# A change to a kernel

A Trainium2 kernel in Tile. Each change is traced through the code before it is run; then its result is given, and at the end why.

## The inputs

From the reference program:

~~~python
D_MODEL = 1024
BATCH = 1
SEQ = 512
DEPTH = 1
N_META = 16
GDN_HEADS = 8
GDN_DK = 128
GDN_DV = 128
CONV_WIDTH = 4
CHUNK = 64
ATT_HEADS = 8
ATT_KV_HEADS = 2
ATT_HD = 128
ATT_GROUP = ATT_HEADS // ATT_KV_HEADS
IDX_HEADS = 8
IDX_HD = 64
TOPK_MAX = 256
Q_BLOCK = 128
ROPE_THETA = 10000.0
D_FF = 4 * D_MODEL
EPS = 1e-6
GDN_QK_W = GDN_HEADS * GDN_DK
GDN_V_W = GDN_HEADS * GDN_DV
ATT_Q_W = ATT_HEADS * ATT_HD
ATT_KV_W = ATT_KV_HEADS * ATT_HD
SPLITS = (GDN_QK_W, GDN_QK_W, GDN_V_W, GDN_V_W, GDN_HEADS, GDN_HEADS,
          ATT_Q_W, ATT_KV_W, ATT_KV_W, IDX_HEADS * IDX_HD, IDX_HD, IDX_HEADS,
          D_MODEL, D_MODEL)
N_IN = sum(SPLITS)
kernel_name = "hybrid_gdn_dsa_gated_block"
_drawn_inputs = setup_inputs
def setup_inputs(seed: int = 0) -> dict:
    key = jax.random.key(seed)
    ks = jax.random.split(key, 20)
    f32 = jnp.float32
    def nrm(k, shape, scale):
        return jax.random.normal(k, shape, f32) * scale
    def gain(k, shape):
        return 1.0 + 0.02 * jax.random.normal(k, shape, f32)
    dt = jnp.exp(jax.random.uniform(ks[5], (DEPTH, GDN_HEADS), f32, math.log(1e-3), math.log(1e-1)))
    return {
        "x": jax.random.normal(ks[0], (BATCH, SEQ, D_MODEL), f32),
        "meta_tokens": nrm(ks[1], (N_META, D_MODEL), 1.0),
        "pre_mix_norm": gain(ks[2], (DEPTH, D_MODEL)),
        "w_in": nrm(ks[3], (DEPTH, D_MODEL, N_IN), D_MODEL ** -0.5),
        "conv_w": nrm(ks[4], (DEPTH, CONV_WIDTH, 2 * GDN_QK_W + GDN_V_W), CONV_WIDTH ** -0.5),
        "a_log": jnp.log(jax.random.uniform(ks[6], (DEPTH, GDN_HEADS), f32, 1.0, 16.0)),
        "dt_bias": jnp.log(jnp.expm1(dt)),
        "gdn_norm": gain(ks[7], (DEPTH, GDN_DV)),
        "w_branch_gdn": nrm(ks[8], (DEPTH, GDN_V_W, D_MODEL), GDN_V_W ** -0.5),
        "w_branch_dsa": nrm(ks[9], (DEPTH, ATT_Q_W, D_MODEL), ATT_Q_W ** -0.5),
        "w_out": nrm(ks[10], (DEPTH, D_MODEL, D_MODEL), D_MODEL ** -0.5),
        "post_mix_norm": gain(ks[11], (DEPTH, D_MODEL)),
        "pre_mlp_norm": gain(ks[12], (DEPTH, D_MODEL)),
        "w_up": nrm(ks[13], (DEPTH, D_MODEL, D_FF), D_MODEL ** -0.5),
        "w_down": nrm(ks[14], (DEPTH, D_FF, D_MODEL), D_FF ** -0.5),
        "post_mlp_norm": gain(ks[15], (DEPTH, D_MODEL)),
    }
def setup_inputs(seed=0):
    import zlib
    import numpy as np
    out = dict(_drawn_inputs(seed))
    spreads = {}
    factors = {'gdn_norm': 3.797, 'post_mix_norm': 3.79, 'pre_mlp_norm': 13.824, 'post_mlp_norm': 17.705}
    for name, (base, spread) in spreads.items():
        noise = np.random.default_rng([zlib.crc32(name.encode()), seed]).standard_normal(out[name].shape)
        drawn = base * np.exp(spread * noise) if base else spread * noise
        out[name] = __import__('jax').numpy.asarray(drawn.astype(out[name].dtype))
    for name, factor in factors.items():
        out[name] = (out[name] * factor).astype(out[name].dtype)
    return out
~~~

## The kernel

This version passes the check below. Parts that the changes do not touch are left out, as marked.

~~~python
import math
from contextlib import ExitStack
import numpy as np
import concourse.bass as bass
import concourse.tile as tile
from concourse import mybir
from concourse._compat import with_exitstack
F32 = mybir.dt.float32
F32R = mybir.dt.float32r
I32 = mybir.dt.int32
AF = mybir.ActivationFunctionType
ALU = mybir.AluOpType
AX = mybir.AxisListType
PSUM = bass.MemoryType.PSUM
DRAM = bass.MemoryType.DRAM
P = 128
D = 1024
KT = D // P
NM = 16
L = 512
T = NM + L
HT = T // 2
NH = 8
NT = L // P
DFF = 4096
EPS = 1e-6
BIG = 1e30
TOPK = 128
IDX_H = 8
IDX_D = 64
S4 = {"a": 4 * T, "b": 4 * L}
@with_exitstack
def hybrid_block(ctx: ExitStack, tc: tile.TileContext, io: dict):
    nc = tc.nc
    V, S, G, TE = nc.vector, nc.scalar, nc.gpsimd, nc.tensor
    def pool(name, bufs=1, stack=ctx, **kw):
        return stack.enter_context(tc.tile_pool(name=name, bufs=bufs, **kw))
    def f(ap):
        return ap.bitcast(F32)
    cst = pool("cst")
    wp = pool("wp")
    wk = pool("wk")
    pp = pool("pp", bufs=3, space=PSUM)
    sp = pool("sp", bufs=5, space=PSUM)
    dr = pool("dr", space=DRAM)
    gctx = ExitStack()
    slots = pool("slots", stack=gctx)
    nctx = ExitStack()
    npool = pool("npool", stack=nctx, side="right")
    def ptile(name, p=None):
        return (p or pp).tile([P, 512], F32, tag="ps", name=name)
    def stile(name):
        return ptile(name, sp)
    def const(name, shape, dt=F32, tag=None):
        return cst.tile(shape, dt, tag=tag or name, name=name)
# ... lines 56 to 58 left out
    tri1 = wk.tile([P, 2, P], F32, tag="tb", name="tri1", bufs=2)
# ... lines 60 to 64 left out
    S.activation(const("act", [P, 1]), one, AF.Square)
    gT = const("gT", [P, KT])
    nc.sync.dma_start(gT, io["preT"])
    convw = const("convw", [P, 24, 4])
    nc.gpsimd.dma_start(convw, io["convT"])
# ... lines 70 to 73 left out
    def wload(src, n, name, spare=False):
        raw = wp.tile([P, 1024], F32, tag="raw", name=f"raw_{name}", bufs=2)
        nc.sync.dma_start(raw[:, :n], src)
        if spare:
            hi = wk.tile([P, 1024], F32R, tag="tb", name=f"hi_{name}", bufs=2)
            lo = cst.tile([P, 1024], F32R, tag="st", name=f"lo_{name}", bufs=2)
        else:
            hi, lo = (wp.tile([P, 1024], F32R, tag="hl", name=f"{x}_{name}", bufs=5) for x in ("hi", "lo"))
        S.copy(hi[:, :n], raw[:, :n])
        V.tensor_tensor(lo[:, :n], raw[:, :n], f(hi[:, :n]), ALU.subtract)
        return hi, lo
    def rsqrt(out, a, shape, tag):
        p, n = shape
        y, t, h = (wk.tile([P, 40], F32, tag=f"rs_{x}", name=f"{x}_{tag}")[:p, :n] for x in "yth")
# ... lines 88 to 92 left out
                V.scalar_tensor_tensor(t, y, y, h, ALU.mult, ALU.mult)
            else:
                V.tensor_tensor(t, y, y, ALU.mult)
                V.tensor_tensor(t, t, h, ALU.mult)
            V.scalar_tensor_tensor(out if it == 2 else y, t, 1.5, y, ALU.add, ALU.mult)
    def negabs(out, a):
        V.tensor_scalar(out.bitcast(I32), a.bitcast(I32), -(2**31), None, ALU.bitwise_or)
    def tokcols(t):
        return (0, NM) if t == 0 else (NM + (t - 1) * P, P)
    nhi = npool.tile([P, KT, T], F32R, name="nhi")
    nlo = npool.tile([P, KT, T], F32R, name="nlo")
    rb = const("rb", [P, T])
    sqs = wk.tile([P, T], F32, tag="ca", name="sqs", bufs=2)
    xr = slots.tile([P, KT, T], F32, tag="s1", name="xr")
    sq = [slots.tile([P, 4096], F32, tag=("s5", "s6")[x], name=f"sq{x}")[:, : 4 * T].rearrange("p (k t) -> p k t", t=T) for x in range(2)]
    for k in range(KT):
        nc.sync.dma_start(xr[:, k, :], io["hT"][:, k, :])
        if k == 0:
            w_misc = wload(io["w_misc"], 8 * 88, "misc")
        S.activation(nhi[:, k, :], xr[:, k, :], AF.Copy, scale=gT[:, k : k + 1])
        V.scalar_tensor_tensor(nlo[:, k, :], xr[:, k, :], gT[:, k : k + 1], f(nhi[:, k, :]), ALU.mult, ALU.subtract)
        if k in (0, 2, 4):
            G.tensor_tensor(sq[k // 4][:, k % 4, :], xr[:, k, :], xr[:, k, :], ALU.mult)
        else:
            S.activation(sq[k // 4][:, k % 4, :], xr[:, k, :], AF.Square)
        if k:
            V.tensor_tensor(sqs, sqs if k > 1 else sq[0][:, 0, :], sq[k // 4][:, k % 4, :], ALU.add)
    def token_scales():
        ssn = stile("ssn")
        rn_a = const("rn_a", [P, 5])
        rn = const("rn", [P, 5])
        V.memset(rn_a, 1.0)
        for t in range(5):
            c, n = tokcols(t)
            TE.matmul(ssn[:n, t : t + 1], sqs[:, c : c + n], one, start=True, stop=True)
        V.tensor_scalar(rn_a[:, 1:5], ssn[:, 1:5], 1.0 / D, EPS, ALU.mult, ALU.add)
        V.tensor_scalar(rn_a[:NM, 0:1], ssn[:NM, 0:1], 1.0 / D, EPS, ALU.mult, ALU.add)
        rsqrt(rn, rn_a, (P, 5), "n")
        def rows():
            pb, pc = stile("pb"), stile("pc")
            for t in range(5):
                c, n = tokcols(t)
                dg = wk.tile([P, P], F32, tag="cb", name=f"dg{t}", bufs=2)
                V.tensor_scalar(dg[:n, :n], ident[:n, :n], rn[:n, t : t + 1], None, ALU.mult)
                if t:
                    TE.matmul(pb[:, c - NM : c - NM + n], ones, dg, start=True, stop=True)
                else:
                    TE.matmul(pc[:, :n], ones[:n, :], dg[:n, :n], start=True, stop=True)
            S.copy(rb[:, :NM], pc[:, :NM])
            S.copy(rb[:, NM:], pb)
        return rn, rows
    marks, todo = [], []
    def later(keep=0, part=None):
        while len(todo) > keep:
            if part is None:
                todo.pop(0)()
            else:
                with tc.issue_after(marks[part].ins):
                    todo.pop(0)()
    def proj_a(w, name, moving=None, m=P, full=True):
        hi, lo = w
        mh, ml, base = moving if moving is not None else (nhi, nlo, 0 if full else NM)
        marks.clear()
        parts = [(ptile(f"pa_{name}_{i}"), c, HT) for i, c in enumerate((0, HT))] if full else [(ptile(f"pa_{name}"), 0, L)]
        for pt, c, n in parts:
            for k in range(KT):
                ws, ms = slice(k * m, (k + 1) * m), slice(base + c, base + c + n)
                TE.matmul(pt[:m, :n], hi[:, ws], mh[:, k, ms], start=(k == 0), stop=False)
                TE.matmul(pt[:m, :n], hi[:, ws], ml[:, k, ms], start=False, stop=False)
                mark = TE.matmul(pt[:m, :n], lo[:, ws], mh[:, k, ms], start=False, stop=(k == KT - 1))
                if k == KT - 1:
                    marks.append(mark)
        return parts
    misc = const("misc", [96, T])
    G.memset(misc[64:96, :], 0.0)
    for pt, c, n in proj_a(w_misc, "misc", m=88):
        S.copy(misc[:88, c : c + n], pt[:88, :n])
    scp = stile("scp")
    for t in range(1, 5):
        c, n = tokcols(t)
        TE.transpose(scp[:, (t - 1) * 32 : t * 32], misc[64:96, c : c + n], ident[64:96, 64:96])
    TE.transpose(scp[:NM, 128:160], misc[64:96, 0:NM], ident[64:96, 64:96])
    sc = const("sc", [P, 5, 32])
    G.memset(sc[:, 0, :], 0.0)
    rn, scale_rows = token_scales()
    rn3 = rn.rearrange("p (a o) -> p a o", o=1)
    V.tensor_tensor(sc[:, 1:5, :], scp[:, 0:128].rearrange("p (a b) -> p a b", b=32), rn3[:, 1:5].to_broadcast([P, 4, 32]), ALU.mult)
    V.tensor_scalar(sc[:NM, 0, :], scp[:NM, 128:160], rn[:NM, 0:1], None, ALU.mult)
    scale_rows()
    def small(name, n=5):
        return const(name, [P, n, NH])
    beta, gg, t1, t2, t3 = (small(x) for x in ("beta", "gg", "t1", "t2", "t3"))
    S.activation(t1, sc[:, :, 0:8], AF.Tanh, scale=0.5)
# ... lines 186 to 196 left out
    V.scalar_tensor_tensor(t3, t3, 1.0, t1, ALU.add, ALU.mult)
    V.tensor_scalar(gg, gg, 0.0, None, ALU.max)
    V.scalar_tensor_tensor(gg, t3, 2.0, gg, ALU.mult, ALU.add)
    ea = const("ea", [P, NH])
# ... lines 201 to 215 left out
    S.activation(egl, gl, AF.Exp)
    V.tensor_tensor(kts, gl, gc, ALU.subtract)
    last_exp = S.activation(kts, kts, AF.Exp)
    gtp = stile("gtp")
    TE.transpose(gtp[:32, 0:P], gc[:, 1:5, :].rearrange("p a b -> p (a b)"), ident)
    TE.transpose(gtp[:NH, P : P + NM], gc[:NM, 0, :], ident[:NM, :NM])
    gts = wk.tile([32, P + NM], F32, tag="cb", name="gts", bufs=2)
    V.tensor_copy(gts[:, 0:P], gtp[:32, 0:P])
    V.tensor_copy(gts[:NH, P : P + NM], gtp[:NH, P : P + NM])
    gcd = dr.tile([32, P], F32, name="gcd")
    gcdm = dr.tile([NH, NM], F32, name="gcdm")
    G.dma_start(gcd, gts[:, 0:P])
    G.dma_start(gcdm, gts[:NH, P : P + NM])
    E = slots.tile([P, 32, P], F32, tag="s2", name="E")
    for h in range(NH):
        G.dma_start(E[:, 4 * h : 4 * h + 4, :], gcd.rearrange("(o j h) c -> h o j c", o=1, h=NH)[h].broadcast_to([P, NT, P]))
    zsp = cst.tile([P, 1024], F32, tag="st", name="zsp", bufs=2)[:NM]
    Em, Lmm = (zsp[:, o : o + P].rearrange("p (h s) -> p h s", s=NM) for o in (768, 896))
    G.dma_start(Em, gcdm.rearrange("(o a) b -> o a b", o=1).broadcast_to([NM, NH, NM]))
    V.tensor_tensor(Em, Em, gc[:NM, 0, :].rearrange("p (h o) -> p h o", o=1).to_broadcast([NM, NH, NM]), ALU.subtract)
    negabs(Em, Em)
    def decay_abs(h):
        e = E[:, 4 * h : 4 * h + 4, :]
        V.tensor_tensor(e, e, gc[:, 1:5, h : h + 1].to_broadcast([P, NT, P]), ALU.subtract)
        negabs(e, e)
    silu = []
    def conv(g, c0, parts_of, out, name, wide=False):
        if wide:
            both = wk.tile([P, 2, T], F32, tag="tb", name=f"cb_{name}", bufs=2)
            cv, y = both[:, 0, :], both[:, 1, : T - c0]
        else:
            cv = wk.tile([P, T], F32, tag="cv", name=f"cv_{name}", bufs=2)
            y = wk.tile([P, T], F32, tag="y", name=f"cy_{name}", bufs=2)[:, : T - c0]
        for pt, c, n in parts_of:
            S.copy(cv[:, c : c + n], pt[:, :n])
        V.tensor_tensor(cv, cv, rb, ALU.mult)
        S.activation(y, cv[:, c0:], AF.Copy, scale=convw[:, g, 3:4])
        for s in range(1, 4):
            o = max(c0, s)
            V.scalar_tensor_tensor(y[:, o - c0 :], cv[:, o - s : T - s], convw[:, g, 3 - s : 4 - s], y[:, o - c0 :], ALU.mult, ALU.add)
        with tc.issue_after(last_exp.ins):
            silu.append(S.activation(y if out is None else out, y, AF.Silu))
        return y
    kT = slots.tile([P, NH, T], F32, tag="s1", name="kT")
    ssk = const("ssk", [P, 2, 5, 4])
    G.memset(ssk[:, :, 0, :], 1.0)
    rk = const("rk", [P, 2, 5, 4])
    a1, a2, a3 = (small(x) for x in ("a1", "a2", "a3"))
    LD = 4 * (32 * P + 32)
    ld = [dr.tile([16, LD], F32, name=f"ld{x}") for x in range(2)]
    lam = slots.tile([P, 4096], F32, tag="s6", name="lam")
    lhs = slots.tile([P, 32, P], F32, tag="s3", name="lhs")
    lt = lam[:, 0:1024].rearrange("p (r s) -> p r s", s=32)
    XL = lam[:, 1024:3072].rearrange("p (i c) -> p i c", c=64)
    L1 = lam[:, 3072:4096].rearrange("p (i c) -> p i c", c=32)
    def keys(h):
        w = wload(io["w_k"][h], 1024, f"k{h}")
        parts = proj_a(w, f"k{h}")
        later(1, 0)
        sq = conv(8 + h, 0, parts, kT[:, h, :], f"k{h}", wide=h % 4 > 1)
        S.activation(sq, kT[:, h, :], AF.Square)
        todo.append(lambda: key_norms(h, sq))
    def key_norms(h, sq):
        ps = stile(f"kss{h}")
        for t in range(5):
            c, n = tokcols(t)
            TE.matmul(ps[:n, t : t + 1], sq[:, c : c + n], one, start=True, stop=True)
        x = h // 4
        S.copy(ssk[:, x, 1:5, h % 4], ps[:, 1:5])
        S.copy(ssk[:NM, x, 0, h % 4 : h % 4 + 1], ps[:NM, 0:1])
    def products(x):
        nonlocal last_exp
        h0 = 4 * x
        if x == 0:
            with tc.issue_after(silu[-1].ins):
# ... lines 291 to 300 left out
        for h in range(h0, h0 + 4):
            gp = stile(f"gp{h}")
            for j in range(NT):
                kt = kT[:, h, NM + j * P : NM + (j + 1) * P]
                TE.matmul(gp[:, j * P : (j + 1) * P], kt, kt, start=True, stop=True)
            for j in range(NT):
# ... lines 307 to 321 left out
    def products_lead():
        gpm = stile("gpm")
        for h in range(NH):
            TE.matmul(gpm[:NM, h * NM : (h + 1) * NM], kT[:, h, 0:NM], kT[:, h, 0:NM], start=True, stop=True)
        for h in range(NH):
            V.scalar_tensor_tensor(Lmm[:, h, :], gpm[:NM, h * NM : (h + 1) * NM], a1[:NM, 0, h : h + 1], Em[:, h, :], ALU.mult, ALU.mult)
    xd = dr.tile([32, 4, 32, 32], F32, name="xd")
    yd = dr.tile([32, 4, 32, 32], F32, name="yd")
    lm_ = dr.tile([NH, NM, NM], F32, name="lm_")
    ym_ = dr.tile([NH, NM, NM], F32, name="ym_")
    def substitute(nlane, n, lt, x, tmp):
        G.memset(x, 0.0)
        G.memset(x.rearrange("p a b -> p (a b)")[:, 0 : n * n : n + 1], 1.0)
        for s in range(n - 1):
            a, b = n - 1 - s, s + 1
            tv = tmp[:, : a * b].rearrange("p (a b) -> p a b", b=b)
            V.tensor_tensor(tv, lt[:, s + 1 :, s : s + 1].to_broadcast([nlane, a, b]), x[:, s : s + 1, :b].to_broadcast([nlane, a, b]), ALU.mult)
            V.tensor_tensor(x[:, s + 1 :, :b], x[:, s + 1 :, :b], tv, ALU.subtract)
            yield
        V.tensor_copy(tmp.rearrange("p (a b) -> p a b", b=n), x.rearrange("p a b -> p b a"))
    Ym = const("Ym", [NM, NH, NM])
    Y = [slots.tile([P, S4[x]], F32, tag=f"s4{x}", name=f"Y{x}")[:, :2048].rearrange("p (i c) -> p i c", c=P) for x in "ab"]
    def inverse():
        lx, ltmp = (wk.tile([P, 1024], F32, tag="tb", name=f"sub{x}", bufs=2) for x in range(2))
# ... lines 346 to 366 left out
    def advance(n):
        for _ in range(n):
            next(inv, None)
    vb = slots.tile([P, 32, P], F32, tag="s5", name="vb")
    vbm = cst.tile([NM, NH, P], F32, tag="st", name="vbm", bufs=2)
    for h in range(NH):
        w = wload(io["w_v"][h], 1024, f"v{h}")
        parts = proj_a(w, f"v{h}")
        later(1, 0)
        vT = conv(16 + h, 0, parts, None, f"v{h}")
        if h == 1:
            products(1)
# ... lines 379 to 382 left out
        def value_rows(h=h, vT=vT):
            ps, pm = stile(f"vtp{h}"), stile(f"vtm{h}")
            for j in range(NT):
                TE.transpose(ps[:, j * P : (j + 1) * P], vT[:, NM + j * P : NM + (j + 1) * P], ident)
            TE.transpose(pm[:NM, 0:P], vT[:, 0:NM], ident)
            for j in range(NT):
                S.mul(vb[:, 4 * h + j, :], ps[:, j * P : (j + 1) * P], a2[:, 1 + j, h : h + 1])
            S.mul(vbm[:, h, :], pm[:NM, 0:P], a2[:NM, 0, h : h + 1])
        todo.append(value_rows)
    qT = slots.tile([P, NH, L], F32, tag="s3", name="qT")
    ssq = const("ssq", [P, NT, NH])
    for h in range(NH):
        w = wload(io["w_q"][h], 1024, f"q{h}")
        q = qT[:, h, :]
        parts = proj_a(w, f"q{h}")
        later(1, 0)
        sq = conv(h, NM, parts, q, f"q{h}")
        S.activation(sq, q, AF.Square)
        def scores(h=h, q=q, sq=sq):
            ps = stile(f"qss{h}")
            for j in range(NT):
                TE.matmul(ps[:, j : j + 1], sq[:, j * P : (j + 1) * P], one, start=True, stop=True)
            S.copy(ssq[:, :, h], ps[:, 0:NT])
            pa = stile(f"qk{h}")
            for j in range(NT):
                c = j * P
                TE.matmul(pa[:, c : c + P], kT[:, h, NM + c : NM + c + P], q[:, c : c + P], start=True, stop=True)
            e = E[:, 4 * h : 4 * h + 4, :]
            V.tensor_tensor(e, pa.rearrange("p (j c) -> p j c", c=P), e, ALU.mult)
        todo.append(scores)
        advance(5)
    later()
    rq, rqq = small("rq", NT), small("rqq", NT)
    advance(60)
# ... lines 417 to 420 left out
    def rows_part(pt, pairs, lhs, t, cs, first=True, last=True):
        for i, (c, (hi, lo)) in enumerate(pairs):
            for kk in range(2):
                lh, ll = lhs(2 * c + kk, t)
                whi, wlo = (a.rearrange("p (k d) -> p k d", k=2)[:, kk, cs] for a in (hi, lo))
                beg, end = first and i + kk == 0, last and i == len(pairs) - 1 and kk == 1
                TE.matmul(pt, lh, whi, start=beg, stop=False)
                TE.matmul(pt, lh, wlo, start=False, stop=False)
                TE.matmul(pt, ll, whi, start=False, stop=end)
    def proj_half(src, name, lhs, evac):
        pts = [stile(f"{name}{t}") for t in range(4)]
        for c in range(4):
            w = wload(src[c], 1024, f"{name}{c}")
            for t in range(NT):
                rows_part(pts[t], [(c, w)], lhs, t, slice(0, 512), c == 0, c == 3)
        for t in range(NT):
            evac(pts[t], t)
    def proj_rows(src, name, lhs, evac, done, more=lambda t: None, tail=0):
        proj_half(src[0], f"{name}a", lhs, lambda pt, t: evac(pt, t, 0, 512, 0))
        ws = [(c, wload(src[1, c], 1024, f"{name}b{c}", spare=c < 2)) for c in range(4)]
        for t in range(NT):
            cuts = (512, 1024) if t < NT - 1 or not tail else (512, 768, 1024)
            for i in range(len(cuts) - 1):
                n = cuts[i + 1] - cuts[i]
                pt = ptile(f"{name}b{t}{i}")[:, :n]
                rows_part(pt, ws, lhs, t, slice(cuts[i] - 512, cuts[i + 1] - 512))
                evac(pt, t, cuts[i], n, 1 + i)
            done(t, len(cuts))
            if t:
                more(t - 1)
# ... lines 451 to 453 left out
    zn = slots.tile([P, NT, D], F32, tag="s6", name="zn")
    def z_products():
        for hf in range(4):
            ws = [wload(io["w_z"][hf, c], 1024, f"z{hf}{c}") for c in range(2)]
            for t in range(NT):
                pt = ptile(f"pb_z{hf}{t}")[:, :256]
                ts = slice(NM + t * P, NM + (t + 1) * P)
                for k in range(KT):
                    whi, wlo = (a[:, (k % 4) * 256 : (k % 4) * 256 + 256] for a in ws[k // 4])
                    TE.matmul(pt, nhi[:, k, ts], whi, start=(k == 0), stop=False)
                    TE.matmul(pt, nhi[:, k, ts], wlo, start=False, stop=False)
                    mm = TE.matmul(pt, nlo[:, k, ts], whi, start=False, stop=(k == KT - 1))
                    if k % (KT // 2) == KT // 2 - 1 and k < KT - 1:
                        yield mm
                zg = wk.tile([P, T], F32, tag=("y", "cv")[t % 2], name=f"zg{hf}{t}", bufs=2)[:, :256]
# ... lines 469 to 476 left out
    def fill(n):
        nonlocal filled
        for _ in range(n):
            filled = next(zgen, filled)
    def behind():
        return tc.issue_after(filled.ins) if filled is not None else ExitStack()
    fill(5)
    Mt = wk.tile([P, 1024], F32, tag="tb", name="Mt", bufs=2)
    for half in range(2):
        pm, py = stile(f"pm{half}"), stile(f"py{half}")
# ... lines 487 to 493 left out
        for q in range(2):
            r1 = slice(64 * q, 64 * q + 32)
            S.copy(Mt[r1, half * 512 : half * 512 + 512], pm[r1, :])
        with behind():
            for q in range(2):
# ... lines 499 to 507 left out
    for qd in range(4):
        pm, py = stile(f"pm2{qd}"), stile(f"py2{qd}")
        M2 = wk.tile([64, 512], F32, tag="tb", name=f"M2{qd}", bufs=2)
        with behind():
            for i in range(8):
                e = qd * 8 + i
                TE.matmul(pm[:64, 64 * i : 64 * i + 64], XL[64:128, e, :], Y[e // 16][64:128, e % 16, 64:128], start=True, stop=True)
        S.copy(M2[:, :512], pm[:64, :])
        fill(1 if qd < 3 else 0)
        with behind():
# ... lines 518 to 522 left out
    def ktok(cols, n, col, h0, name):
        ps = stile(f"ktp{name}")
        for i in range(4):
            TE.transpose(ps[:n, i * P : (i + 1) * P], kT[:, h0 + i, cols], ident)
        kt = wk.tile([P, 512], F32, tag="cc", name=f"kt{name}", bufs=2)[:n].rearrange("p (a b) -> p a b", b=P)
        V.tensor_tensor(kt, ps[:n].rearrange("p (a b) -> p a b", b=P), kts[:n, col, h0 : h0 + 4].rearrange("p (a o) -> p a o", o=1).to_broadcast([n, 4, P]), ALU.mult)
        return kt
    def hs(i):
        return slice(i * P, (i + 1) * P)
    def recurrence():
        st = cst.tile([P, NH, P], F32, tag="st", name="st_m", bufs=2)
        grp = (0, 4)
        kt = [ktok(slice(0, NM), NM, 0, h0, f"m{h0}") for h0 in grp]
        for a, h0 in enumerate(grp):
# ... lines 537 to 539 left out
            wsb = wk.tile([P, 512], F32, tag="cb", name=f"wm{h0}", bufs=2)[:NM]
# ... lines 541 to 544 left out
        for j in range(NT):
            last = j == NT - 1
            c = slice(NM + j * P, NM + (j + 1) * P)
            st2 = None if last else cst.tile([P, NH, P], F32, tag="st", name=f"st_{j}", bufs=2)
            sso = wk.tile([P, NH], F32, tag="sso", name=f"sso{j}", bufs=2)
            osb = wk.tile([P, NH, P], F32, tag="tb", name=f"osb{j}", bufs=2)
# ... lines 551 to 555 left out
            for h0 in grp:
                R[h0] = wk.tile([P, 512], F32, tag="ca", name=f"R{j}{h0}", bufs=2)
# ... lines 558 to 560 left out
            for h0 in grp:
# ... lines 562 to 564 left out
                wsb[h0] = wk.tile([P, 512], F32, tag="cb", name=f"w{j}{h0}", bufs=2)
# ... lines 566 to 593 left out
            ro = wk.tile([P, NH], F32, tag="ro", name=f"ro{j}", bufs=2)
# ... lines 595 to 599 left out
    with tc.high_priority(offset=600):
        recurrence()
    def split(hi, lo, src):
        S.copy(hi, src)
        V.tensor_tensor(lo, src, f(hi), ALU.subtract)
    def rope_tables(name):
        tb = wk.tile([P, 2, T], F32, tag="tb", name=f"tb_{name}", bufs=2)
        nc.sync.dma_start(tb, io[name])
        for i in range(2):
            V.tensor_tensor(tb[:, i, :], tb[:, i, :], rb, ALU.mult)
        return tb
    def rope(parts, tb, half, base, out, name, np_=P):
        for pt, c, n in parts:
            u = wk.tile([P, T], F32, tag="y", name=f"ru_{name}{c}", bufs=2)
            b = base + c
            for s in range(0, np_, half):
                d = s ^ half
                S.copy(u[d : d + half, :n], pt[s : s + half, :n])
            V.tensor_tensor(u[:np_, :n], u[:np_, :n], tb[:np_, 1, b : b + n], ALU.mult)
            o = out[:np_, c : c + n]
            V.tensor_tensor(o, pt[:np_, :n], tb[:np_, 0, b : b + n], ALU.mult)
            V.tensor_tensor(o, o, u[:np_, :n], ALU.add)
    tbi = rope_tables("rope_i")
    ik = cst.tile([P, 2, T], F32R, tag="st", name="ik", bufs=2)
    ikr = wk.tile([P, T], F32, tag="cv", name="ikr", bufs=2)
# ... lines 625 to 629 left out
    iq = slots.tile([P, 8, L], F32R, tag="s1", name="iq")
    def index_queries(m):
        w = wload(io["w_iq"][m], 1024, f"iq{m}")
        r = wk.tile([P, T], F32, tag="cv", name=f"iqr{m}", bufs=2)[:, :L]
        rope(proj_a(w, f"iq{m}", full=False), tbi, 32, NM, r, f"iq{m}")
        for x in range(2):
            a, b = slice(64 * x, 64 * x + 64), slice(64 - 64 * x, 128 - 64 * x)
            S.copy(iq[a, 2 * m + x, :], r[a])
            V.tensor_tensor(iq[b, 2 * m + x, :], r[a], f(iq[a, 2 * m + x, :]), ALU.subtract)
# ... lines 639 to 642 left out
    ak = slots.tile([P, S4["a"]], F32R, tag="s4a", name="ak").rearrange("p (x g t) -> p x g t", x=2, g=2)
    mask = slots.tile([P, S4["b"]], F32, tag="s4b", name="mask")[:, : sum(nks)]
    def index_scores(i):
        nk = nks[i]
        parts = [(0, nk)] if nk <= 512 else [(0, nk // 2), (nk // 2, nk // 2)]
        acc = mask[:, offs[i] : offs[i] + nk]
        for h in range(IDX_H):
            rows = slice(64 * (h % 2), 64 * (h % 2) + 64)
            qs = slice(i * P, (i + 1) * P)
            r = wk.tile([P, T], F32, tag="ca", name=f"ir{i}{h}", bufs=2)[:, :nk]
# ... lines 653 to 663 left out
    def gate(wname, m, out):
        w = wload(io[wname][m], 1024, f"{wname}{m}")
        ((pt, _, _),) = proj_a(w, f"{wname}{m}", full=False)
        V.tensor_tensor(out, pt, rb[:, NM:], ALU.mult)
        S.activation(out, out, AF.Tanh, scale=0.5)
    yhi = slots.tile([P, NH, L], F32R, tag="s3", name="yhi")
    ylo = slots.tile([P, NH, L], F32R, tag="s2", name="ylo")
    mg = slots.tile([P, KT, L], F32, tag="s5", name="mg")
    def gdn_rows():
        for h in range(NH):
            ps = stile(f"yt{h}")
            for j in range(NT):
                TE.transpose(ps[:, j * P : (j + 1) * P], zn[:, j, h * P : (h + 1) * P], ident)
            split(yhi[:, h, :], ylo[:, h, :], ps)
    def gate_a(m):
        gate("w_ga", m, mg[:, m, :])
    def branch_a(m):
        w = wload(io["w_bg"][m], 1024, f"bg{m}")
        ((pt, _, _),) = proj_a(w, f"bg{m}", moving=(yhi, ylo, 0), full=False)
        V.scalar_tensor_tensor(mg[:, m, :], mg[:, m, :], 1.0, pt, ALU.add, ALU.mult)
# ... lines 684 to 687 left out
    av = [cst.tile([P, 5, 256], F32R, tag="st", name=f"av{x}", bufs=2) for x in range(2)]
    V.memset(misc, 0.0)
    S.copy(av[0][0:96, 4, :], misc[:, 0:256])
    for g in range(2):
        w = wload(io["w_ak"][g], 1024, f"ak{g}")
        r = wk.tile([P, T], F32, tag="cv", name=f"akr{g}", bufs=2)
        rope(proj_a(w, f"ak{g}"), tba, 64, 0, r, f"ak{g}")
        split(ak[:, 0, g, :], ak[:, 1, g, :], r)
    for g in range(2):
        w = wload(io["w_av"][g], 1024, f"av{g}")
        vT = wk.tile([P, T], F32, tag="cv", name=f"avT{g}", bufs=2)
        for pt, c, n in proj_a(w, f"av{g}"):
            V.tensor_tensor(vT[:, c : c + n], pt[:, :n], rb[:, c : c + n], ALU.mult)
        ps, pm = stile(f"avp{g}"), stile(f"avm{g}")
# ... lines 702 to 710 left out
    def queries(g, r_):
        if r_ == 0:
            aq.append(slots.tile([P, 2, 4, L], F32R, tag=("s6", "s3")[g], name=f"aq{g}"))
        w = wload(io["w_aq"][4 * g + r_], 1024, f"aq{g}{r_}")
        query_done(g, r_, proj_a(w, f"aq{g}{r_}", full=False))
    def query_done(g, r_, parts):
        a = aq[g]
        r = wk.tile([P, T], F32, tag="cv", name=f"aqr{g}{r_}", bufs=2)[:, :L]
        rope(parts, tba, 64, NM, r, f"aq{g}{r_}")
        split(a[:, 0, r_, :], a[:, 1, r_, :], r)
    for r_ in range(4):
        queries(0, r_)
    for i in range(NT):
        nk = nks[i]
        mk = mask[:, offs[i] : offs[i] + nk]
        m8 = wk.tile([P, 8], F32, tag="m8", name=f"m8{i}", bufs=2)
        if i == 0:
            rev = wk.tile([P, 512], F32, tag="cc", name="rev", bufs=2)[:, :nk]
# ... lines 729 to 741 left out
    lms = slots.tile([P, 2, 4, T], F32, tag="s1", name="lms")
    scale = float(P) ** -0.5
    pm3 = [wk.tile([P, 512], F32R, tag="cc", name=f"pm3{x}", bufs=2)[0:96, :] for x in range(2)]
    for x in range(2):
        S.copy(pm3[x], misc[:, 0:512])
    sgb = slots.tile([P, KT, L], F32, tag="s2", name="sgb")
    aq.append(slots.tile([P, 2, 4, L], F32R, tag="s3", name="aq1"))
    def dense_products():
        for x in range(12):
            src = io["w_aq"][4 + x] if x < 4 else io["w_gb"][x - 4]
            hi, lo = wload(src, 1024, f"dense{x}")
            pt = ptile(f"pa_dense{x}")
            for k in range(KT):
                ws = slice(k * P, (k + 1) * P)
                TE.matmul(pt, hi[:, ws], nhi[:, k, NM:], start=(k == 0), stop=False)
                TE.matmul(pt, hi[:, ws], nlo[:, k, NM:], start=False, stop=False)
                mm = TE.matmul(pt, lo[:, ws], nhi[:, k, NM:], start=False, stop=(k == KT - 1))
                if k % 2 == 1 and k < KT - 1:
                    yield mm
            if x < 4:
# ... lines 762 to 768 left out
    def dense_piece():
        nonlocal passed
        passed = next(dense, passed)
    def after_piece():
        return tc.issue_after(passed.ins) if passed is not None else ExitStack()
    def softmax(g, i):
        nk = nks[i]
        parts = [(0, nk)] if nk <= 512 else [(0, nk // 2), (nk // 2, nk // 2)]
        qs = slice(i * P, (i + 1) * P)
        a = aq[g]
        lm = lms[:, i % 2, :, :nk]
        mx = wk.tile([P, 3, 4], F32, tag="mx", name=f"mx{i}{g}", bufs=2)
        for r_ in range(4):
            with after_piece():
                init = -3.0e38
                for pi, (o, n) in enumerate(parts):
                    ps = stile(f"as{i}{g}{r_}{o}")
                    TE.matmul(ps[:, :n], a[:, 0, r_, qs], ak[:, 0, g, o : o + n], start=True, stop=False)
# ... lines 787 to 789 left out
                    V.tensor_tensor_reduce(
                        out=lm[:, r_, o : o + n], in0=ps[:, :n], in1=mask[:, offs[i] + o : offs[i] + o + n],
                        scale=1.0, scalar=init, op0=ALU.add, op1=ALU.max, accum_out=m_,
                    )
                    init = m_
            if r_ % 2:
                dense_piece()
        nm, sm, rs = (wk.tile([P, 4], F32, tag=x, name=f"{x}{i}{g}", bufs=2) for x in ("nm", "sm", "rs"))
        V.tensor_scalar(nm, mx[:, len(parts) - 1, :], -scale, None, ALU.mult)
        for r_ in range(4):
            S.activation(lm[:, r_, :], lm[:, r_, :], AF.Exp, bias=nm[:, r_ : r_ + 1], scale=scale, accum_out=sm[:, r_ : r_ + 1])
        V.reciprocal(rs, sm)
        for r_ in range(4):
            V.tensor_scalar(lm[:, r_, :], lm[:, r_, :], rs[:, r_ : r_ + 1], None, ALU.mult)
        return lm
    def weigh(g, po, t, ph, pl):
        gs = slice(g * P, (g + 1) * P)
        if pl is None:
            TE.matmul(po, av[0][0:96, 4, gs], ph, start=False, stop=True)
        else:
            TE.matmul(po, av[0][:, t, gs], ph, start=(t == 0), stop=False)
            TE.matmul(po, av[0][:, t, gs], pl, start=False, stop=False)
            TE.matmul(po, av[1][:, t, gs], ph, start=False, stop=False)
    def values(g, i, lm):
# ... lines 814 to 816 left out
        held = []
        for t in range(i + 2):
            c, n = (NM + t * P, P) if t <= i else (0, NM)
            ps = stile(f"apt{i}{g}{t}")
            with after_piece():
                for r_ in range(4):
                    TE.transpose(ps[:n, r_ * P : (r_ + 1) * P], lm[:, r_, c : c + n], ident)
                if len(held) == 2:
                    weigh(g, po, *held.pop(0))
            dense_piece()
            if n == NM:
                pm = pm3[i % 2]
                S.copy(pm[0:NM], ps[:NM])
                S.copy(pm[64 : 64 + NM], ps[:NM])
                V.tensor_tensor(pm[32 : 32 + NM], ps[:NM], f(pm[0:NM]), ALU.subtract)
                held.append((t, pm, None))
            else:
                ph = wk.tile([P, 512], F32R, tag="ca", name=f"ph{i}{g}{t}", bufs=2)
                pl = wk.tile([P, 512], F32R, tag="cb", name=f"pl{i}{g}{t}", bufs=2)
                split(ph, pl, ps)
                held.append((t, ph, pl))
        while held:
            with after_piece():
                weigh(g, po, *held.pop(0))
        split(a[:, 0, :, qs], a[:, 1, :, qs], po.rearrange("p (a b) -> p a b", b=P))
    for _ in range(2):
# ... lines 843 to 851 left out
    for _ in dense:
# ... lines 853 to 856 left out
    mhi = slots.tile([P, KT, L], F32R, tag="s1", name="mhi")
    mlo_ = [slots.tile([P, S4[x]], F32R, tag=f"s4{x}", name=f"mlo{x}")[:, :2048].rearrange("p (k t) -> p k t", t=L) for x in "ab"]
    mlo = [mlo_[k // 4][:, k % 4, :] for k in range(KT)]
    for m in range(KT):
        w = wload(io["w_bd"][m], 1024, f"bd{m}")
        hi, lo = w
        pt = ptile(f"bd{m}")
        for k in range(KT):
            oh, ol = (aq[k // 4][:, x, k % 4, :] for x in range(2))
            ws = slice(k * P, (k + 1) * P)
            TE.matmul(pt, hi[:, ws], oh, start=(k == 0), stop=False)
            TE.matmul(pt, hi[:, ws], ol, start=False, stop=False)
            TE.matmul(pt, lo[:, ws], oh, start=False, stop=(k == KT - 1))
        tm = wk.tile([P, T], F32, tag="y", name=f"tm{m}", bufs=2)[:, :L]
        V.scalar_tensor_tensor(tm, sgb[:, m, :], 1.0, pt, ALU.add, ALU.mult)
        V.tensor_tensor(tm, tm, mg[:, m, :], ALU.add)
        split(mhi[:, m, :], mlo[m], tm)
    h2 = slots.tile([P, NT, D], F32, tag="s3", name="h2")
    n2h = mp.tile([P, KT, L], F32R, name="n2h")
    n2l = mp.tile([P, KT, L], F32R, name="n2l")
    gx = slots.tile([P, 4, D], F32, tag="s5", name="gx")
    gpost = gx[:, 0, :]
    G.dma_start(gpost, io["post_mix_norm"].broadcast_to([P, D]))
    gmT = const("gmT", [P, KT])
    G.dma_start(gmT, io["pre_mlpT"])
    rmlp = const("rmlp", [P, NT])
    rmd = const("rmd", [P, NT])
    xs = slots.tile([P, NT, D], F32, tag="s6", name="xs")
    nc.sync.dma_start(xs, io["x"].rearrange("(t p) d -> p t d", p=P))
    ss2 = const("ss2", [P, NT, 4])
    last_n2 = None
    def rms(out, a, t, sc_, name):
        v = wk.tile([P, 1], F32, tag="rv", name=f"rv_{name}", bufs=2)
        if a.shape[-1] > 1:
            V.reduce_sum(v, a, axis=AX.X)
            a = v
        V.tensor_scalar(v, a, sc_, EPS, ALU.mult, ALU.add)
        rsqrt(out, v, (P, 1), name)
    def mix_done(t, n):
        r1 = wk.tile([P, 1], F32, tag="r1", name=f"r1{t}", bufs=2)
        rms(r1, ss2[:, t, :n], t, 0.25 / D, f"mix{t}")
        V.tensor_scalar(r1, r1, 0.5, None, ALU.mult)
        for b in range(2):
            x = slice(512 * b, 512 * b + 512)
            V.scalar_tensor_tensor(h2[:, t, x], h2[:, t, x], r1, xs[:, t, x], ALU.mult, ALU.add)
    def mix_more(t):
        nonlocal last_n2
        ts = slice(t * P, (t + 1) * P)
        for b in range(2):
            ps = stile(f"n2t{t}{b}")
            for k in range(4):
                kk = 4 * b + k
                TE.transpose(ps[:, k * P : (k + 1) * P], h2[:, t, kk * P : (kk + 1) * P], ident)
            for k in range(4):
                kk = 4 * b + k
                last_n2 = S.activation(n2h[:, kk, ts], ps[:, k * P : (k + 1) * P], AF.Copy, scale=gmT[:, kk : kk + 1])
                V.scalar_tensor_tensor(n2l[:, kk, ts], ps[:, k * P : (k + 1) * P], gmT[:, kk : kk + 1], f(n2h[:, kk, ts]), ALU.mult, ALU.subtract)
    def mlp_scale(t):
        s1 = wk.tile([P, 1], F32, tag="s1", name=f"s1{t}", bufs=2)
        S.activation(gx[:, 2 + t % 2, :], h2[:, t, :], AF.Square, accum_out=s1)
        rms(rmlp[:, t : t + 1], s1, t, 1.0 / D, f"n2{t}")
        V.tensor_tensor(rmlp[:, t : t + 1], rmlp[:, t : t + 1], rmlp[:, t : t + 1], ALU.mult)
        V.tensor_scalar(rmd[:, t : t + 1], rmlp[:, t : t + 1], rmlp[:, t : t + 1], 1.0 / D, ALU.mult, ALU.mult)
    def o_evac(pt, t, c0, n, i):
        cs = slice(c0, c0 + n)
        V.tensor_tensor(h2[:, t, cs], pt, gpost[:, cs], ALU.mult)
        jk = wk.tile([P, T], F32, tag="ca", name=f"jk{i}{t}", bufs=2)[:, :n]
        S.activation(jk, pt, AF.Square, accum_out=ss2[:, t, i : i + 1])
# ... lines 925 to 928 left out
    gfin = [wk.tile([P, 512], F32, tag="cc", name=f"gfin{x}", bufs=2) for x in range(2)]
    for x in range(2):
        G.dma_start(gfin[x], io["post_mlp_norm"][:, 512 * x : 512 * x + 512].broadcast_to([P, 512]))
    acc_ = [slots.tile([P, S4[x]], F32, tag=f"s4{x}", name=f"macc{x}")[:, :2048].rearrange("p (t d) -> p t d", d=D) for x in "ab"]
    acc = [acc_[t // 2][:, t % 2, :] for t in range(NT)]
    ss3 = const("ss3", [P, NT, 4])
    NG = DFF // 1024
    us = {}
    def up_tile(g, i, w, c0, n):
        uh, ul = us[g]
        nm = f"up{g}{i}{c0}"
        hi, lo = w
        pt = ptile(nm)[:, :n]
        ms = slice(c0, c0 + n)
        for k in range(KT):
            ws = slice(k * P, (k + 1) * P)
            TE.matmul(pt, hi[:, ws], n2h[:, k, ms], start=(k == 0), stop=False)
            TE.matmul(pt, hi[:, ws], n2l[:, k, ms], start=False, stop=False)
            TE.matmul(pt, lo[:, ws], n2h[:, k, ms], start=False, stop=(k == KT - 1))
        r = wk.tile([P, T], F32, tag="cv", name=f"r{nm}", bufs=2)[:, :n]
        S.activation(r, pt, AF.Relu)
        u = wk.tile([P, T], F32, tag="y", name=f"u{nm}", bufs=2)[:, :n]
        V.tensor_tensor(u, r, r, ALU.mult)
        split(uh[:, i, ms], ul[:, i, ms], u)
    def up(g):
        uh = slots.tile([P, 8, L], F32R, tag=("s2", "s6")[g % 2], name=f"uh{g}")
        ul = slots.tile([P, 8, L], F32R, tag=("s1", "s5")[g % 2], name=f"ul{g}")
        us[g] = (uh, ul)
        first = 4 if g == 0 else 0
        ws = [wload(io["w_up"][8 * g + i], 1024, f"up{g}{i}", spare=i % 2 == 1) for i in range(first)]
        for c0 in (0, 256):
            for i in range(first):
                up_tile(g, i, ws[i], c0, 256)
        for i in range(first, 8):
            up_tile(g, i, wload(io["w_up"][8 * g + i], 1024, f"up{g}{i}"), 0, L)
    def down(g):
        uh, ul = us[g]
        last = g == NG - 1
        def d_evac(pt, t, c0, n, i):
            cs = slice(c0, c0 + n)
            a = acc[t][:, cs]
            if g == 0:
                S.copy(a, pt)
            else:
                V.tensor_tensor(a, a, pt, ALU.add)
            if last:
                jk = wk.tile([P, T], F32, tag="ca", name=f"jd{i}{t}", bufs=2)[:, :n]
                if c0 + n == D and t == NT - 1:
                    V.tensor_tensor_reduce(out=jk, in0=a, in1=a, scale=1.0, scalar=0.0, op0=ALU.mult, op1=ALU.add, accum_out=ss3[:, t, i : i + 1])
                else:
                    S.activation(jk, a, AF.Square, accum_out=ss3[:, t, i : i + 1])
                G.tensor_tensor(a, a, gfin[c0 // 512][:, c0 % 512 : c0 % 512 + n], ALU.mult)
        def out(t, n):
            r3 = wk.tile([P, 1], F32, tag="r1", name=f"r3{t}", bufs=2)
            rms(r3, ss3[:, t, :n], t, rmd[:, t : t + 1], f"fin{t}")
            V.tensor_tensor(r3, r3, rmlp[:, t : t + 1], ALU.mult)
            for x in (slice(0, 512), slice(512, 1024)) if t < NT - 1 else (slice(0, 512), slice(512, 768), slice(768, 1024)):
                o = acc[t][:, x]
                V.scalar_tensor_tensor(o, o, r3, h2[:, t, x], ALU.mult, ALU.add)
                nc.sync.dma_start(io["out"][t * P : (t + 1) * P, x], o)
        def lhs(k, t):
            return uh[:, k, t * P : (t + 1) * P], ul[:, k, t * P : (t + 1) * P]
        if last:
            proj_rows(io["w_down"][g], f"d{g}", lhs, d_evac, out, tail=1)
# ... lines 993 to 1001 left out
    gctx.close()
def layout(x, meta_tokens, pre_mix_norm, w_in, conv_w, a_log, dt_bias, gdn_norm, w_branch_gdn, w_branch_dsa, w_out,
           post_mix_norm, pre_mlp_norm, w_up, w_down, post_mlp_norm):
    def cols(w, c0, n, width=P):
        k = w.shape[0] // P
        a = np.asarray(w)[:, c0 : c0 + n * width].reshape(k, P, n, width)
        return a.transpose(2, 1, 0, 3).reshape(n, P, k * width)
    w = np.asarray(w_in)[0]
    h = np.concatenate([np.asarray(meta_tokens), np.asarray(x)[0]], axis=0)
    o = {
        "hT": h.T.reshape(KT, P, T).transpose(1, 0, 2),
        "x": np.asarray(x)[0],
        "preT": np.asarray(pre_mix_norm)[0].reshape(KT, P).T,
        "convT": np.asarray(conv_w)[0].reshape(4, 24, P).transpose(2, 1, 0),
        "a_log": a_log, "dt_bias": dt_bias,
        "w_q": cols(w, 0, 8), "w_k": cols(w, 1024, 8), "w_v": cols(w, 2048, 8),
        "w_misc": cols(np.concatenate([w[:, 6160:6224], w[:, 4096:4112], w[:, 6224:6232]], axis=1), 0, 1, 88)[0],
    }
    def quarters(w):
        a = np.asarray(w).reshape(2, 4, P, 4, 256)
        return a.transpose(3, 0, 2, 1, 4).reshape(4, 2, P, 1024)
    def rows(w):
        a = np.asarray(w).reshape(-1, 4, 2, P, 2, 512)
        return a.transpose(0, 4, 1, 3, 2, 5).reshape(-1, 2, 4, P, 1024)
    def table(dim):
        e = (-(np.arange(0, dim, 2, dtype=np.float32)) / np.float32(dim)).astype(np.float64)
        inv = (10000.0**e).astype(np.float32)
        ang = np.arange(T, dtype=np.float32)[None, :] * inv[:, None]
        c, s = np.cos(ang), np.sin(ang)
        r = P // dim
        return np.stack([np.tile(np.concatenate([c, c]), (r, 1)), np.tile(np.concatenate([-s, s]), (r, 1))], axis=1).astype(np.float32)
    o.update({
        "rope_a": table(128), "rope_i": table(64),
        "gdn_norm": gdn_norm, "post_mix_norm": post_mix_norm, "pre_mlpT": np.asarray(pre_mlp_norm)[0].reshape(KT, P).T, "post_mlp_norm": post_mlp_norm,
        "w_z": quarters(w[:, 3072:4096]), "w_aq": cols(w, 4112, 8), "w_ak": cols(w, 5136, 2), "w_av": cols(w, 5392, 2),
        "w_iq": cols(w, 5648, 4), "w_ga": cols(w, 6232, 8), "w_gb": cols(w, 7256, 8),
        "w_bg": cols(np.asarray(w_branch_gdn)[0], 0, 8), "w_bd": cols(np.asarray(w_branch_dsa)[0], 0, 8),
        "w_out": rows(np.asarray(w_out)[0])[0], "w_up": cols(np.asarray(w_up)[0], 0, 32),
        "w_down": rows(np.asarray(w_down)[0]),
    })
    return {k: np.ascontiguousarray(v) for k, v in o.items()}
OUT = "out"
def kernel(**inputs):
    import concourse.bacc as bacc
    from concourse.bass_utils import run_bass_kernel_spmd
    arrays = layout(**inputs)
    nc = bacc.Bacc("TRN2", target_bir_lowering=False, num_devices=1)
    io = {k: nc.dram_tensor(k, a.shape, mybir.dt.from_np(a.dtype), kind="ExternalInput").ap() for k, a in arrays.items()}
    io[OUT] = nc.dram_tensor(OUT, (L, D), F32, kind="ExternalOutput").ap()
    with tile.TileContext(nc) as tc:
        hybrid_block(tc, io)
    r = run_bass_kernel_spmd(nc, [arrays], core_ids=[0])
    return r.results[0][OUT].reshape(1, L, D)
~~~

## The check

Each version is built for the chip and then run in the instruction-level simulator with its race detector on. The run must end, and the outputs must be finite and agree with the reference within bounds. A version can fail by a data race, a semaphore race, a deadlock, NaN or inf, wrong values, a read of memory that it has not written, or a refusal by the build. The simulator fills memory that was never written with NaN and refuses most reads of bytes that still belong to an earlier tile. Tile gives a tile its slot at its first write; tiles of one tag take their slots in the order in which the code first writes them, while other ready work may be reordered; a deadlock over slots is found when the kernel is built.

## Change 1, to the kernel above

~~~diff
--- before.py
+++ after.py
@@ -28,6 +28,7 @@
 TOPK = 128
 IDX_H = 8
 IDX_D = 64
+NHEAD = 3
 S4 = {"a": 4 * T, "b": 4 * L}
 @with_exitstack
 def hybrid_block(ctx: ExitStack, tc: tile.TileContext, io: dict):
@@ -105,10 +106,21 @@
     sqs = wk.tile([P, T], F32, tag="ca", name="sqs", bufs=2)
     xr = slots.tile([P, KT, T], F32, tag="s1", name="xr")
     sq = [slots.tile([P, 4096], F32, tag=("s5", "s6")[x], name=f"sq{x}")[:, : 4 * T].rearrange("p (k t) -> p k t", t=T) for x in range(2)]
+    heads = [(88 * 2 * (i > 0) + 256 * max(i - 1, 0), 88 if i == 0 else P) for i in range(NHEAD + 1)]
+    hps = [[ptile(f"hd{i}{x}", pp if i > 1 and i + x != 4 else sp) for x in range(2)] for i in range(NHEAD + 1)]
+    def head_weights(k):
+        n = 2 * 88 + 256 * NHEAD
+        raw = wp.tile([P, 1024], F32, tag="raw", name=f"raw_head{k}", bufs=2)
+        nc.sync.dma_start(raw[:, : 2 * 88], io["w_misc"][:, k * 88 : (k + 2) * 88])
+        nc.sync.dma_start(raw[:, 2 * 88 : n].rearrange("p (h c) -> p h c", h=NHEAD), io["w_k"][:NHEAD, :, k * P : (k + 2) * P].rearrange("h p c -> p h c"))
+        hi, lo = (wp.tile([P, 1024], F32R, tag="hl", name=f"{x}_head{k}", bufs=5) for x in ("hi", "lo"))
+        S.copy(hi[:, :n], raw[:, :n])
+        V.tensor_tensor(lo[:, :n], raw[:, :n], f(hi[:, :n]), ALU.subtract)
+        return hi, lo
     for k in range(KT):
         nc.sync.dma_start(xr[:, k, :], io["hT"][:, k, :])
-        if k == 0:
-            w_misc = wload(io["w_misc"], 8 * 88, "misc")
+        if k % 2 == 0:
+            hw = head_weights(k)
         S.activation(nhi[:, k, :], xr[:, k, :], AF.Copy, scale=gT[:, k : k + 1])
         V.scalar_tensor_tensor(nlo[:, k, :], xr[:, k, :], gT[:, k : k + 1], f(nhi[:, k, :]), ALU.mult, ALU.subtract)
         if k in (0, 2, 4):
@@ -117,6 +129,13 @@
             S.activation(sq[k // 4][:, k % 4, :], xr[:, k, :], AF.Square)
         if k:
             V.tensor_tensor(sqs, sqs if k > 1 else sq[0][:, 0, :], sq[k // 4][:, k % 4, :], ALU.add)
+        for (o, m), pts in zip(heads, hps):
+            ws = slice(o + k % 2 * m, o + k % 2 * m + m)
+            for x in range(2):
+                ms = slice(x * HT, x * HT + HT)
+                TE.matmul(pts[x][:m, :HT], hw[0][:, ws], nhi[:, k, ms], start=(k == 0), stop=False)
+                TE.matmul(pts[x][:m, :HT], hw[0][:, ws], nlo[:, k, ms], start=False, stop=False)
+                TE.matmul(pts[x][:m, :HT], hw[1][:, ws], nhi[:, k, ms], start=False, stop=(k == KT - 1))
     def token_scales():
         ssn = stile("ssn")
         rn_a = const("rn_a", [P, 5])
@@ -163,10 +182,20 @@
                 if k == KT - 1:
                     marks.append(mark)
         return parts
+    def conv_columns(name, wide=False):
+        if wide:
+            both = wk.tile([P, 2, T], F32, tag="tb", name=f"cb_{name}", bufs=2)
+            return both[:, 0, :], both[:, 1, :]
+        return [wk.tile([P, T], F32, tag=x, name=f"{x}_{name}", bufs=2) for x in ("cv", "y")]
     misc = const("misc", [96, T])
     G.memset(misc[64:96, :], 0.0)
-    for pt, c, n in proj_a(w_misc, "misc", m=88):
-        S.copy(misc[:88, c : c + n], pt[:88, :n])
+    for x in range(2):
+        S.copy(misc[:88, x * HT : x * HT + HT], hps[0][x][:88, :HT])
+    headc = []
+    for i in range(NHEAD):
+        headc.append(conv_columns(f"k{i}", wide=i % 4 > 1))
+        for x in range(2):
+            (S.copy if x else V.tensor_copy)(headc[i][0][:, x * HT : x * HT + HT], hps[1 + i][x][:, :HT])
     scp = stile("scp")
     for t in range(1, 5):
         c, n = tokcols(t)
@@ -239,13 +268,9 @@
         V.tensor_tensor(e, e, gc[:, 1:5, h : h + 1].to_broadcast([P, NT, P]), ALU.subtract)
         negabs(e, e)
     silu = []
-    def conv(g, c0, parts_of, out, name, wide=False):
-        if wide:
-            both = wk.tile([P, 2, T], F32, tag="tb", name=f"cb_{name}", bufs=2)
-            cv, y = both[:, 0, :], both[:, 1, : T - c0]
-        else:
-            cv = wk.tile([P, T], F32, tag="cv", name=f"cv_{name}", bufs=2)
-            y = wk.tile([P, T], F32, tag="y", name=f"cy_{name}", bufs=2)[:, : T - c0]
+    def conv(g, c0, parts_of, out, name, wide=False, columns=None):
+        cv, y = columns or conv_columns(name, wide)
+        y = y[:, : T - c0]
         for pt, c, n in parts_of:
             S.copy(cv[:, c : c + n], pt[:, :n])
         V.tensor_tensor(cv, cv, rb, ALU.mult)
@@ -269,10 +294,12 @@
     XL = lam[:, 1024:3072].rearrange("p (i c) -> p i c", c=64)
     L1 = lam[:, 3072:4096].rearrange("p (i c) -> p i c", c=32)
     def keys(h):
-        w = wload(io["w_k"][h], 1024, f"k{h}")
-        parts = proj_a(w, f"k{h}")
-        later(1, 0)
-        sq = conv(8 + h, 0, parts, kT[:, h, :], f"k{h}", wide=h % 4 > 1)
+        if h < NHEAD:
+            sq = conv(8 + h, 0, [], kT[:, h, :], f"k{h}", columns=headc[h])
+        else:
+            parts = proj_a(wload(io["w_k"][h], 1024, f"k{h}"), f"k{h}")
+            later(1, 0)
+            sq = conv(8 + h, 0, parts, kT[:, h, :], f"k{h}", wide=h % 4 > 1)
         S.activation(sq, kT[:, h, :], AF.Square)
         todo.append(lambda: key_norms(h, sq))
     def key_norms(h, sq):
~~~

### Trace

Step 1. The hunks in order.
- `NHEAD = 3` is a new constant.
- `heads`, `hps` and `head_weights` are new: eight PSUM tiles of tag "ps" in `pp` and `sp`, tiles of tags "raw" and "hl", and slices of `io["w_misc"]` and `io["w_k"]`. The `w_misc` load goes away.
- The input loop over `k` gains 24 matmuls per trip into `hps`.
- `conv_columns` is factored out (tags "tb", "cv", "y"). `misc` is filled from `hps[0]`, and `headc` is filled from `hps[1..3]`.
- `conv` takes `columns`.
- `keys(h)` for h < 3 skips its load, `proj_a` and `later(1, 0)`.

Step 2. PSUM space. The selector is `pp if i > 1 and i + x != 4 else sp`. For i=0 and i=1 it gives four tiles in sp. For i=2, x=0 and x=1 go to pp (sums 2 and 3). For i=3, x=0 goes to pp (sum 3) and x=1 to sp (sum 4). That makes 3 in pp and 5 in sp, against `bufs=3` and `bufs=5`. All eight banks are held through the loop. Does anything written inside the loop need a ninth? The loop's printed code writes no other PSUM tile; `ssn`, `scp`, `pb` and `pc` come after it. First writes in the k=0 trip run 00, 01, 10, 11, 20, 21, 30, 31, so each pool fills exactly.

Step 3. Accumulation. Each tile is one 2 KiB bank and holds one group of 264 columns. `start=(k == 0)` is on the first of three matmuls, and `stop=(k == KT - 1)` on the third at k=7. The PSUM page of the Trainium skill says a first_mm clears bits over the whole bank in the quadrants written. With one group per bank, eight interleaved groups cannot clear one another. With m=88 the quadrants cover 96 partitions, but only `[:88]` is read. Closed.

Step 4. Weight indices. n = 176 + 768 = 944, which fits 1024. `heads` gives (0, 88), (176, 128), (432, 128), (688, 128). At k=0 the first DMA brings misc columns 0:176, and the second brings `[3, P, 256]` of `w_k` reordered to p h c, landing at 176, 432 and 688.
k=0, head 1: ws = 176:304, which is k-block 0. k=1: ws = 304:432, block 1, from the same `hw`. k=5: `hw` comes from k=4, and ws for misc is 88:176, holding source columns 5*88:6*88. k=7: from k=6, the last head's slice is 816:944, block 7 of head 2.
`cols` lays weights out as (k, width) within each head, so the blocks agree. Every byte of 0:944 that `S.copy(hi[:, :n], raw[:, :n])` reads is written by one of the two DMAs.

Step 5. Slots of "raw" and "hl". Four calls use 2 raw slots and 5 hl slots. k=0 and k=2 take four hl slots; k=4 takes the fifth and then one from k=0, released after the k=1 matmuls. Those matmuls need only `hps`, `nhi` and `nlo`, none of which waits on k=4. No cycle.

Step 6. Operand legality. `hi`, `lo`, `nhi` and `nlo` are F32R, the moving width is 264, and stationary widths are 88 or 128, as in `proj_a`. The DMAs are HWDGE without cast, and the SBUF view has the partition as dim 0 with later dims stepping inside the row. Legal by the DMA page's rule on non-leading dims.

Step 7. Evacuation. `misc[:88, ...]` covers both halves 0:264 and 264:528, T=528. For each head, V copies x=0 and S copies x=1. Could the two engines collide in PSUM? They read different tiles and so different banks. The memset of `misc[64:96]` by G precedes the S copies in code and overlaps them at 64:88, so Tile orders it as before.

Step 8. Does `scp` deadlock for an sp slot? It is the sixth sp tile. `hps[0][0]` is freed by a copy into `misc`, a constant tile, which waits for no slot. `ssn`, `pb` and `pc` follow from `hps[0][1]`, `hps[1]` and onward. Head 0 and head 1 copy into "cv" slots 1 and 2, which no printed earlier line has taken. Head 2 copies into "tb", whose only printed earlier user is `tri1`, with a second slot available. Lines 60 to 64, 186 to 196 and 201 to 215 could hold another "tb" user and are left out. In printed order `tri1`, k2, k3 is the same succession as before.

Step 9. The moved lifetime of "cv" and "y". `cv` of k0 and k1 lives from the evacuation to the conv in `keys(0)` and `keys(1)`. No printed line between takes those tags. `y` of k0 is not written until `S.activation(y, cv[:, c0:], ...)`, so it takes its slot then, in order k0, k1. Can k4's `y` wait for ever? It needs `key_norms(0)` done, which reads `sq`.
With `later` skipped for h < 3, `todo` is [0, 1, 2] on entry to `keys(3)`. There `proj_a` fills `marks` with two entries, and `later(1, 0)` pops 0 and 1. That leaves [2], then 3 is appended: the same list as before. So both reads of "y" are emitted ahead of `y` for k4.

Step 10. `marks[part]` when `marks` is empty? The misc call that once filled it is gone, but the first printed `later(1, 0)` now comes after `proj_a` of k3. The calls of `keys` and `products(0)` lie in omitted lines and cannot be checked.

Step 11. "tb" for k3 needs the slot of `tri1`; k2's slot stays until `key_norms(2)`. That holds in the earlier order too, since `key_norms(2)` was then also still pending when k3 was written.

Step 12. `conv` with `parts_of=[]`: the copy loop runs zero times, then `V.tensor_tensor(cv, cv, rb, ALU.mult)` reads columns 0:528, all written in step 7. `rb` is filled in `rows()`, called by `scale_rows()`, before `keys`. `y[:, : T - c0]` keeps 528 for keys and 512 for queries, as the old slices did. `columns or ...` meets a nonempty tuple or list. The result is the same three-product sum for the same head, and `8 + h` picks the same conv row.

Step 13. Names: `y_k0` could equal a name that `rsqrt` forms from a tag in omitted lines. The tags differ ("y" against "rs_y"), and the effect of a repeated name is unknown, so nothing rests on it. SBUF gains no tag and no larger tile.

Step 14. Weighing. No fault was met. The riskiest new access is holding all eight banks open while `scp` wants a ninth; `S.copy(misc[:88, x * HT : x * HT + HT], hps[0][x][:88, :HT])` closes it by freeing sp slots without needing one. What stays open is unseen "tb" users, the calls of `keys` and `products(0)`, and the effect of a repeated name. The forecast is that the version passes.

Verdict before the run: it passes the check (chance of passing: 87 in 100).

### Result

The version passed the check.

## Why change 1 passed

A near version deadlocked:

~~~text
DeadlockException: Deadlock detected!
Tile hd30_111 (needed by I-141, InstMatmult from kernel.py::129) is waiting for a slot of tag 'ps' of pool 'sp' (bufs=5); all of that tag's slots are held by hd00_105, hd01_106, hd10_107, hd11_108, hd21_110.
Tile lo_head4_244 (needed by I-246, InstTensorTensor from kernel.py::85) is waiting for a slot of tag 'hl' of pool 'wp' (bufs=5); all of that tag's slots are held by hi_head0_116, hi_head2_179, hi_head4_243, lo_head0_117, lo_head2_180.
Tile raw_k3_541 (needed by I-542, InstDMACopy from kernel.py::78) is waiting for a slot of tag 'raw' of pool 'wp' (bufs=2); all of that tag's slots are held by raw_head4_241, raw_head6_305.
[cut]
~~~

From that version to this one (the hunks that bear on the fault; 6 others are left out):

~~~diff
--- before.py
+++ after.py
@@ -108,11 +107,19 @@
     xr = slots.tile([P, KT, T], F32, tag="s1", name="xr")
     sq = [slots.tile([P, 4096], F32, tag=("s5", "s6")[x], name=f"sq{x}")[:, : 4 * T].rearrange("p (k t) -> p k t", t=T) for x in range(2)]
-    heads = [(0, 88)] + [(88 + P * i, P) for i in range(NHEAD)]
-    hps = [[ptile(f"hd{i}{x}", sp if i < 2 or i + x == 3 else pp) for x in range(2)] for i in range(len(heads))]
-    hw = None
+    heads = [(88 * 2 * (i > 0) + 256 * max(i - 1, 0), 88 if i == 0 else P) for i in range(NHEAD + 1)]
+    hps = [[ptile(f"hd{i}{x}", pp if i > 1 and i + x != 4 else sp) for x in range(2)] for i in range(NHEAD + 1)]
+    def head_weights(k):
+        n = 2 * 88 + 256 * NHEAD
+        raw = wp.tile([P, 1024], F32, tag="raw", name=f"raw_head{k}", bufs=2)
+        nc.sync.dma_start(raw[:, : 2 * 88], io["w_misc"][:, k * 88 : (k + 2) * 88])
+        nc.sync.dma_start(raw[:, 2 * 88 : n].rearrange("p (h c) -> p h c", h=NHEAD), io["w_k"][:NHEAD, :, k * P : (k + 2) * P].rearrange("h p c -> p h c"))
+        hi, lo = (wp.tile([P, 1024], F32R, tag="hl", name=f"{x}_head{k}", bufs=5) for x in ("hi", "lo"))
+        S.copy(hi[:, :n], raw[:, :n])
+        V.tensor_tensor(lo[:, :n], raw[:, :n], f(hi[:, :n]), ALU.subtract)
+        return hi, lo
     for k in range(KT):
         nc.sync.dma_start(xr[:, k, :], io["hT"][:, k, :])
         if k % 2 == 0:
-            hw = wload(io["w_head"][k // 2], 2 * WHEAD, f"head{k}")
+            hw = head_weights(k)
         S.activation(nhi[:, k, :], xr[:, k, :], AF.Copy, scale=gT[:, k : k + 1])
         V.scalar_tensor_tensor(nlo[:, k, :], xr[:, k, :], gT[:, k : k + 1], f(nhi[:, k, :]), ALU.mult, ALU.subtract)
~~~

The place easiest to break is how the eight accumulators are divided between two pools. The line `pp if i > 1 and i + x != 4 else sp` puts 20, 21 and 30 in `pp` and 00, 01, 10, 11 and 31 in `sp`, an exact fit.

The near version wrote `sp if i < 2 or i + x == 3 else pp`. Both (2,1) and (3,0) sum to 3, so `sp` was asked for six tiles and `pp` for two. The message names exactly this: `hd30_111` waits for an `sp` slot held by `hd00`, `hd01`, `hd10`, `hd11` and `hd21`.

The deciding rule, slots per tag and pool, comes from the code's `bufs` and from the message. After the loop, copies into `misc`, "cv" and "tb" empty the banks.

On a chip. No chip run of this version is shown, and a pass in the simulator leaves that open.

The trace in hindsight. The forecast was right. Step 2 decided it: its count of three tiles in `pp` and five in `sp` is the count that the near version missed. Step 8 covers the later demand for `scp`. The pass settles, for this build, the doubts left open about unseen "tb" users, about the unprinted calls of `keys` and `products(0)` in steps 8 and 10, and about names such as `y_k0` in step 13. Step 14 ranked the wait of `scp` as the riskiest access; the near run shows that the pool split is at least as easy to get wrong.

To carry over. When accumulators are kept open across a whole loop and spread over several PSUM pools by an index expression, evaluate it for every index pair and compare each pool's count with its `bufs`; a total that fits all banks is not enough.
